# A change to a kernel

A Trainium2 kernel in Tile. Each change is traced through the code before it is run; then its result is given, and at the end why.

## The inputs

From the reference program:

~~~python
D_MODEL = 1024
BATCH = 1
SEQ = 1024
DEPTH = 2
DEC_BATCH = 8
DEC_SEQ = 1
PAST_LEN = 1024
PAGE_SIZE = 128
N_META = 16
N_A = DEPTH // 2
N_B = DEPTH - N_A
POOL_WINDOWS = (2, 4, 8, 16)
N_POOL_GROUPS = len(POOL_WINDOWS)
POOL_GC = D_MODEL // N_POOL_GROUPS
MAX_POOL = max(POOL_WINDOWS)
POOL_STATE = MAX_POOL - 1
HEAD_DIM = 64
N_HEADS = D_MODEL // HEAD_DIM
N_KV_HEADS = 4
GROUP = N_HEADS // N_KV_HEADS
KV_DIM = N_KV_HEADS * HEAD_DIM
WINDOW = 128
BLOCK = 128
ATTN_SCALE = HEAD_DIM ** -0.5
D_FF = 2816
CONV_W = 3
ALPHA = (2.0 * DEPTH) ** 0.25
BETA = (8.0 * DEPTH) ** -0.25
LN_EPS = 1e-5
NEG = -1e30
kernel_name = "yoco_pool_swa_sink_convffn_step"
_drawn_inputs = setup_inputs
def setup_inputs(seed: int = 0) -> dict:
    key = jax.random.key(seed)
    ks = jax.random.split(key, 26)
    nrm = jax.random.normal
    f32 = jnp.float32
    kv_col_scale = jnp.concatenate([jnp.ones((KV_DIM,), f32), jnp.full((KV_DIM,), BETA, f32)])
    return {
        "x_prompt": nrm(ks[0], (BATCH, SEQ, D_MODEL), f32),
        "x_sample": nrm(ks[1], (DEC_BATCH, DEC_SEQ, D_MODEL), f32),
        "state_pool": nrm(ks[2], (N_A, DEC_BATCH, POOL_STATE, D_MODEL), f32),
        "state_conv": nrm(ks[3], (DEPTH, DEC_BATCH, CONV_W - 1, D_FF), f32),
        "state_k_win": nrm(ks[4], (DEC_BATCH, WINDOW, N_KV_HEADS, HEAD_DIM), f32),
        "state_v_win": nrm(ks[5], (DEC_BATCH, WINDOW, N_KV_HEADS, HEAD_DIM), f32),
        "meta_tokens": nrm(ks[6], (N_META, D_MODEL), f32),
        "pool_w": nrm(ks[7], (N_A, N_POOL_GROUPS, POOL_GC, POOL_GC), f32) * (POOL_GC ** -0.5) * BETA,
        "pool_scale": 1.0 + 0.1 * nrm(ks[8], (N_A, D_MODEL), f32),
        "w_kv": nrm(ks[9], (D_MODEL, 2 * KV_DIM), f32) * (D_MODEL ** -0.5) * kv_col_scale,
        "b_kv": 0.02 * nrm(ks[10], (2 * KV_DIM,), f32),
        "attn_w_q": nrm(ks[11], (N_B, D_MODEL, N_HEADS * HEAD_DIM), f32) * (D_MODEL ** -0.5),
        "attn_b_q": 0.02 * nrm(ks[12], (N_B, N_HEADS * HEAD_DIM), f32),
        "attn_sinks": 0.5 * nrm(ks[13], (N_B, N_HEADS), f32),
        "attn_w_o": nrm(ks[14], (N_B, N_HEADS * HEAD_DIM, D_MODEL), f32) * ((N_HEADS * HEAD_DIM) ** -0.5) * BETA,
        "attn_b_o": 0.02 * nrm(ks[15], (N_B, D_MODEL), f32),
        "ffn_w_in": nrm(ks[16], (DEPTH, D_MODEL, 2 * D_FF), f32) * (D_MODEL ** -0.5),
        "ffn_conv_w": nrm(ks[17], (DEPTH, CONV_W, D_FF), f32) * (CONV_W ** -0.5),
        "ffn_conv_b": 0.02 * nrm(ks[18], (DEPTH, D_FF), f32),
        "ffn_w_out": nrm(ks[19], (DEPTH, D_FF, D_MODEL), f32) * (D_FF ** -0.5) * BETA,
        "ln_mix_g": 1.0 + 0.05 * nrm(ks[20], (DEPTH, D_MODEL), f32),
        "ln_mix_b": 0.02 * nrm(ks[21], (DEPTH, D_MODEL), f32),
        "ln_ffn_g": 1.0 + 0.05 * nrm(ks[22], (DEPTH, D_MODEL), f32),
        "ln_ffn_b": 0.02 * nrm(ks[23], (DEPTH, D_MODEL), f32),
    }
def setup_inputs(seed=0):
    import zlib
    import numpy as np
    out = dict(_drawn_inputs(seed))
    spreads = {}
    factors = {'meta_tokens': 4.21,
     'attn_b_q': 64.0,
     'attn_sinks': 41.341,
     'attn_b_o': 3.982,
     'ffn_conv_b': 8.0}
    for name, (base, spread) in spreads.items():
        noise = np.random.default_rng([zlib.crc32(name.encode()), seed]).standard_normal(out[name].shape)
        drawn = base * np.exp(spread * noise) if base else spread * noise
        out[name] = __import__('jax').numpy.asarray(drawn.astype(out[name].dtype))
    for name, factor in factors.items():
        out[name] = (out[name] * factor).astype(out[name].dtype)
    return out
~~~

## The kernel

This version passes the check below.

~~~python
from contextlib import ExitStack, nullcontext
import concourse.bass as bass
import concourse.tile as tile
from concourse import mybir
from concourse._compat import with_exitstack
F32 = mybir.dt.float32
F32R = mybir.dt.float32r
AF = mybir.ActivationFunctionType
ALU = mybir.AluOpType
AX = mybir.AxisListType
P = 128
D = 1024
KT = D // P
SEQ = 1024
NMETA = 16
NS = 8
DFF = 2816
NF = DFF // P
ALPHA = 2.0 ** 0.5
EPS = 1e-5
NEG = -1e30
WINDOWS = (2, 4, 8, 16)
HALO = 16
CH = (2, 3, 3)
NCH = len(CH)
BLK0 = [sum(CH[:i]) for i in range(NCH)]
WP = [n * P for n in CH]
LEAD = [NMETA + NS] + [0] * (NCH - 1)
WX = [WP[i] + LEAD[i] for i in range(NCH)]
MOFF = NMETA - 2
NV = NS + 2
C_PSC = 0
C_LN = C_PSC + 8
C_CV = C_LN + 64
C_BQ = C_CV + 2 * 4 * NF
C_BK = C_BQ + 8
C_BO = C_BK + 2
NCOL = C_BO + 8
C_XS = 0
C_IC = C_XS + 8 * NS
C_SP = C_IC + 4 * NMETA
NCOL0 = C_SP + 4 * NS * 3
def r32(ap):
    return ap.bitcast(F32)
@with_exitstack
def trunk_kernel(ctx: ExitStack, tc: tile.TileContext, ins: dict, outs: dict):
    nc = tc.nc
    pool = ctx.enter_context(tc.tile_pool(name="sb", bufs=1))
    psum = ctx.enter_context(tc.tile_pool(name="ps", bufs=1, space=bass.MemoryType.PSUM))
    def bank(name, tag="mm"):
        return psum.tile([P, 512], F32, tag=tag, bufs=6 if tag == "mm" else 2, name=name)
    def tmp(shape, name, dt=F32):
        return pool.tile(shape, dt, tag="tmp", bufs=8, name=name)
    def ltmp(shape, name, dt=F32):
        return pool.tile(shape, dt, tag="lt", bufs=5, name=name)
    def tiny(shape, name):
        return pool.tile(shape, F32, tag="tiny", bufs=6, name=name)
    def hslot(shape, name, dt=F32R):
        return pool.tile(shape, dt, tag="h", bufs=12, name=name)
    cols = pool.tile([P, NCOL], F32, name="cols")
    ident = pool.tile([P, P], F32, name="ident")
    mask = pool.tile([P, 2, 256], F32, name="mask")
    nsink = pool.tile([P, 16], F32, name="nsink")
    sinkv = pool.tile([P, 2], F32, name="sinkv")
    ones = pool.tile([P, P], F32R, name="ones")
    epsc = pool.tile([P, 1], F32, name="epsc")
    cr = pool.tile([P, NF, NCH, 2], F32, name="carry")
    gs = pool.tile([P, NF, NS], F32, name="gs")
    pre = pool.tile([P, NF, NS], F32, name="pre")
    kb0 = pool.tile([P, 2, NMETA + NS], F32, name="kb0")
    q32 = pool.tile([P, 8, NV], F32, name="q32")
    def xh_tile(c, m, name, dt=F32R):
        return pool.tile([P, WX[c]], dt, tag=f"xh{c}_{m}", name=f"{name}{c}_{m}")
    xh = [[xh_tile(c, m, "xh") for m in range(KT)] for c in range(NCH)]
    xl = [pool.tile([P, KT, WX[c]], F32R, name=f"xl{c}") for c in range(NCH)]
    def col(i):
        return cols[:, i:i + 1]
    def load_w(src, name, tag="w", pieces=1, w=None):
        raw = pool.tile([P, 1024], F32, tag="raw", bufs=2, name=f"raw_{name}")
        nc.sync.dma_start(raw, src)
        if w is None:
            w = pool.tile([P, 2, 1024], F32R, tag=tag, bufs={"w": 4, "wo": 2}.get(tag, 1), name=f"w_{name}")
        n = 1024 // pieces
        for i in range(pieces):
            s = slice(i * n, (i + 1) * n)
            nc.scalar.copy(w[:, 0, s], raw[:, s])
            nc.gpsimd.tensor_tensor(w[:, 1, s], raw[:, s], r32(w[:, 0, s]), ALU.subtract)
        return w
    halves = tc.dram_tile([4, P, 2, 1024], F32, name="halves")
    def split_ahead():
        srcs = [ins["wk"][i] for i in range(2)] + [ins["wv"][:, 1024 * i:1024 * (i + 1)] for i in range(2)]
        for i, src in enumerate(srcs):
            for a, e in ((0, 384), (384, 768), (768, 1024)):
                lo = ltmp([P, e - a], f"sl{i}_{a}", F32R)
                nc.sync.dma_start(r32(lo), src[:, a:e])
                hi = ltmp([P, e - a], f"sh{i}_{a}", F32R)
                nc.scalar.copy(hi, r32(lo))
                nc.gpsimd.tensor_tensor(lo, r32(lo), r32(hi), ALU.subtract)
                nc.sync.dma_start(halves[i][:, 0, a:e], r32(hi))
                nc.sync.dma_start(halves[i][:, 1, a:e], r32(lo))
                yield
    def load_halves(i, name):
        w = pool.tile([P, 2, 1024], F32R, tag="w", bufs=4, name=f"w_{name}")
        nc.sync.dma_start(r32(w), halves[i])
        return w
    def mm3(out, wts, movs):
        n = len(wts)
        for k in range(n):
            (wh, wl), (mh, ml) = wts[k], movs[k]
            nc.tensor.matmul(out, lhsT=wh, rhs=mh, start=(k == 0), stop=False)
            nc.tensor.matmul(out, lhsT=wh, rhs=ml, start=False, stop=False)
            nc.tensor.matmul(out, lhsT=wl, rhs=mh, start=False, stop=(k == n - 1))
    def wparts(w, nk=KT):
        return [(w[:, 0, k * P:(k + 1) * P], w[:, 1, k * P:(k + 1) * P]) for k in range(nk)]
    def xparts(c, c0, c1):
        return [(xh[c][k][:, c0:c1], xl[c][:, k, c0:c1]) for k in range(KT)]
    def colsum(parts, W, name, on_pe, own=False, split=False, pairs=False, step=KT):
        ps = bank(f"ps_{name}", "ln")[:, :W]
        if on_pe:
            n = KT // 2 if pairs else KT
            for k in range(n):
                if pairs:
                    t = hslot([P, W], f"pr{k}_{name}", F32)
                    (nc.gpsimd if k < n // 2 else nc.vector).tensor_tensor(t, parts(2 * k), parts(2 * k + 1), ALU.add)
                else:
                    t = parts(k)
                nc.tensor.matmul(ps, lhsT=r32(ones), rhs=t, start=(k == 0), stop=(k == n - 1))
            return ps
        s = [None, None]
        for m in range(0, KT, 2):
            i = m // 2 % 2
            a, b = parts(m), parts(m + 1)
            eng = nc.vector if split and i else nc.gpsimd
            if s[i] is None:
                s[i] = a if own else ltmp([P, W], f"s{i}_{name}")
                eng.tensor_tensor(s[i], a, b, ALU.add)
            else:
                eng.tensor_tensor(s[i], s[i], a, ALU.add)
                eng.tensor_tensor(s[i], s[i], b, ALU.add)
            if (m + 2) % step == 0 and m + 2 < KT:
                yield
        s, s1 = s
        nc.gpsimd.tensor_tensor(s, s, s1, ALU.add)
        sh = ltmp([P, W], f"sh_{name}", F32R)
        sl = ltmp([P, W], f"sl_{name}", F32R)
        nc.scalar.copy(sh, s)
        nc.vector.tensor_tensor(sl, s, r32(sh), ALU.subtract)
        nc.tensor.matmul(ps, lhsT=ones, rhs=sh, start=True, stop=False)
        nc.tensor.matmul(ps, lhsT=ones, rhs=sl, start=False, stop=True)
        return ps
    def exp_tables():
        tc.keep_in_program_order(nc.scalar.preload_act_table_set("natural_log_exp_and_others"))
    marks = []
    def layer_norm(*args, **kw):
        for _ in ln_steps(*args, **kw):
            pass
    def ln_steps(z, W, lni, c, xo, name, out=None, on_pe=False, on_pool=(), lnexp=False, split=False, fin=False):
        again = isinstance(z, list)
        if not again:
            zt, z = z, [z[:, m, :] for m in range(KT)]
        mu = yield from colsum(lambda m: z[m], W, "mu" + name, on_pe, split=split, pairs=fin)
        yield
        def sq(m):
            zm = z[m]
            d = nc.vector.tensor_tensor(zm, zm, mu, ALU.subtract)
            if m == KT - 1:
                marks.append(d.ins)
            t = (hslot if fin else ltmp)([P, W], f"sq_{name}_{m}", F32)
            nc.scalar.activation(t, zm, AF.Square)
            return t
        var = yield from colsum(sq, W, "var" + name, on_pe, own=True, split=split, step=2 if again else KT)
        yield
        rstd = ltmp([P, W], f"rstd_{name}")
        if lnexp:
            nc.scalar.activation(rstd, var, AF.Ln, bias=epsc)
            nc.scalar.activation(rstd, rstd, AF.Exp, scale=-0.5)
        else:
            nc.scalar.activation(rstd, var, AF.Sqrt, bias=epsc)
            nc.vector.reciprocal(rstd, rstd)
        yield
        for m in range(KT):
            g, b = col(C_LN + 16 * lni + m), col(C_LN + 16 * lni + 8 + m)
            zm = z[m]
            y = ltmp([P, W], f"y_{name}_{m}") if again else zm
            if m in on_pool:
                nc.gpsimd.tensor_tensor(y, zm, rstd, ALU.mult)
                zm = y
                if again:
                    xh[c][m] = xh_tile(c, m, "xa")
                if fin:
                    nc.gpsimd.tensor_scalar(zm, zm, g, b, ALU.mult, ALU.add)
                else:
                    nc.scalar.activation(zm, zm, AF.Identity, bias=b, scale=g)
                if out is None:
                    h, l = xh[c][m][:, xo:xo + W], xl[c][:, m, xo:xo + W]
                    nc.scalar.copy(h, zm)
                    nc.gpsimd.tensor_tensor(l, zm, r32(h), ALU.subtract)
            else:
                nc.vector.scalar_tensor_tensor(y, zm, g, rstd, ALU.mult, ALU.mult)
                zm = y
                if again:
                    xh[c][m] = xh_tile(c, m, "xa")
                if out is not None:
                    nc.scalar.activation(zm, zm, AF.Identity, bias=b)
                else:
                    h, l = xh[c][m][:, xo:xo + W], xl[c][:, m, xo:xo + W]
                    nc.scalar.activation(h, zm, AF.Identity, bias=b)
                    nc.vector.scalar_tensor_tensor(l, zm, b, r32(h), ALU.add, ALU.subtract)
            if m % 2 == 1:
                if out is not None:
                    nc.sync.dma_start(out[:, m - 1:m + 1, :], zt[:, m - 1:m + 1, :])
                yield
    def acc_tile(c, W, name):
        return pool.tile([P, KT, W], F32, tag=f"acc{c}", name=name)
    def pool_raw(c, g):
        Wr = HALO + WP[c]
        r0 = NMETA + BLK0[c] * P
        raw = pool.tile([P, 2, Wr], F32, tag="wo" if g == 3 else "raw", bufs=2, name=f"praw{c}_{g}")
        nc.sync.dma_start(raw, ins["xq"][:, 2 * g:2 * g + 2, r0:r0 + Wr])
        return raw
    W0 = HALO + NMETA + WP[0]
    raw0 = pool.tile([P, KT, W0], F32, tag="acc1", name="raw0")
    pw = [hslot([P, 2, 2, P], f"pw{g}", F32) for g in range(4)]
    cols0 = ltmp([P, NCOL0], "cols0")
    spt = tmp([P, 4, NS, 15], "spt")
    for k0, k1 in ((0, 2), (6, 8)):
        nc.sync.dma_start(raw0[:, k0:k1], ins["xq"][:, k0:k1, :W0])
        if k0 == 0:
            nc.sync.dma_start(cols0, ins["cols0"])
            nc.sync.dma_start(pw[0], ins["pw"][:, :512])
            nc.sync.dma_start(pw[1], ins["pw"][:, 512:1024])
    nc.sync.dma_start(cols, ins["cols"])
    nc.sync.dma_start(raw0[:, 2:6], ins["xq"][:, 2:6, :W0])
    nc.sync.dma_start(spt, ins["sp"])
    nc.sync.dma_start(pw[2], ins["pw"][:, 1024:1536])
    nc.sync.dma_start(pw[3], ins["pw"][:, 1536:])
    xst = cols0[:, C_XS:C_XS + 8 * NS].rearrange("p (k s) -> p k s", s=NS)
    invc = cols0[:, C_IC:C_IC + 4 * NMETA].rearrange("p (g t) -> p g t", g=4)
    spl = cols0[:, C_SP:C_SP + 12 * NS].rearrange("p (k s r) -> p k s r", s=NS, r=3)
    nc.vector.memset(r32(ones), 1.0 / D)
    nc.vector.memset(epsc, EPS)
    def pool_chunk(c):
        W = WX[c]
        z = acc_tile(c, W, f"zp{c}")
        Ws = WP[c] + (NMETA if c == 0 else 0)
        p0 = HALO + Ws - WP[c]
        if c == 0:
            dsm = ltmp([P, KT, NS], "dsm")
        raws, curs, last = {}, {}, {}
        def sums(g):
            raws[g] = raw0[:, 2 * g:2 * g + 2, :] if c == 0 else pool_raw(c, g)
            for kk in range(2):
                k = 2 * g + kk
                mk = hslot if c and g == 3 else tmp
                bufs = [mk([P, HALO + Ws], f"pt{i}_{c}_{k}", F32) for i in range(1 if g == 0 else 2)]
                cur, sh, lo, i = raws[g][:, kk, :], 1, 0, 0
                while sh < WINDOWS[g]:
                    lo += sh
                    eng = nc.gpsimd if g == 3 or sh == 4 else nc.vector
                    eng.tensor_tensor(bufs[i][:, lo:], cur[:, lo:], cur[:, lo - sh:HALO + Ws - sh], ALU.add)
                    cur, sh, i = bufs[i], sh * 2, 1 - i
                curs[k] = cur
        def rest(g):
            w, raw = WINDOWS[g], raws[g]
            dt = hslot([P, 2, W], f"pd{c}_{g}", F32)
            ks = slice(2 * g, 2 * g + 2)
            for kk in range(2):
                x, cur = raw[:, kk, :], curs[2 * g + kk]
                if c == 0:
                    nc.vector.tensor_tensor(dt[:, kk, :NMETA], cur[:, HALO:HALO + NMETA], invc[:, g, :], ALU.mult)
                    nc.vector.tensor_tensor(dt[:, kk, :NMETA], dt[:, kk, :NMETA], x[:, HALO:HALO + NMETA], ALU.subtract)
                last[g] = nc.vector.scalar_tensor_tensor(dt[:, kk, LEAD[c]:], cur[:, p0:], 1.0 / w, x[:, p0:], ALU.mult, ALU.subtract).ins
            if c == 0:
                if w == 2:
                    nc.vector.tensor_tensor(dsm[:, ks], spl[:, ks, :, 2], xst[:, ks], ALU.add)
                else:
                    st = spl[:, ks] if g == 1 else spt[:, 2 * g - 4:2 * g - 2, :, 16 - w:]
                    nc.vector.tensor_reduce(dsm[:, ks], st, AX.X, ALU.add)
                    nc.vector.tensor_tensor(dsm[:, ks], dsm[:, ks], xst[:, ks], ALU.add)
                nc.vector.scalar_tensor_tensor(dt[:, :, NMETA:NMETA + NS], dsm[:, ks], 1.0 / w, xst[:, ks], ALU.mult, ALU.subtract)
            yield
            nc.scalar.mul(z[:, ks, LEAD[c]:], raw[:, :, p0:], ALPHA)
            if c == 0:
                nc.scalar.mul(z[:, ks, :NMETA], raw[:, :, HALO:HALO + NMETA], ALPHA)
                nc.scalar.mul(z[:, ks, NMETA:NMETA + NS], xst[:, ks], ALPHA)
            for e in range(2):
                m = 2 * g + e
                ps = bank(f"pp{c}_{m}")[:, :W]
                for kk in range(2):
                    nc.tensor.matmul(ps, lhsT=pw[g][:, kk, e, :], rhs=dt[:, kk, :], start=(kk == 0), stop=(kk == 1))
                nc.vector.scalar_tensor_tensor(z[:, m, :], ps, col(C_PSC + m), z[:, m, :], ALU.mult, ALU.add)
        sums(3)
        for g in range(4):
            with tc.issue_after(last[g - 1]) if c == 0 and g else nullcontext():
                if g < 3:
                    sums(g)
                r = rest(g)
                next(r)
            next(r, 0)
        return z
    def cvc(L, j, f):
        return C_CV + (L * 4 + j) * NF + f
    def ffn_pre(L):
        st = pool.tile([P, NF, 2, NS], F32, tag="tmp", bufs=8, name=f"st{L}")
        nc.sync.dma_start(st, ins["sc"][L])
        def bc(j):
            return cols[:, cvc(L, j, 0):cvc(L, j, 0) + NF].rearrange("p (f o) -> p f o", o=1).broadcast_to([P, NF, NS])
        nc.gpsimd.tensor_tensor(pre, st[:, :, 0, :], bc(0), ALU.mult)
        nc.gpsimd.tensor_tensor(pre, pre, bc(3), ALU.add)
        nc.gpsimd.tensor_tensor(st[:, :, 1, :], st[:, :, 1, :], bc(1), ALU.mult)
        nc.gpsimd.tensor_tensor(pre, pre, st[:, :, 1, :], ALU.add)
    silu = []
    def ffn(L, first_w):
        gx0 = [0 if L == 0 or c else MOFF for c in range(NCH)]
        ux0 = [0 if L == 0 or c else NMETA for c in range(NCH)]
        lead = [WX[c] - ux0[c] - WP[c] for c in range(NCH)]
        UW = [WX[c] - ux0[c] for c in range(NCH)]
        wg, wu = first_w
        hts, wos, acc = {}, {}, {}
        def ffn1(f, c, wg, wu):
            W, WG, n = UW[c], WX[c] - gx0[c], WP[c]
            pg = bank(f"pg{L}_{f}_{c}")[:, :WG]
            mm3(pg, wparts(wg), xparts(c, gx0[c], WX[c]))
            pu = bank(f"pu{L}_{f}_{c}")[:, :W]
            mm3(pu, wparts(wu), xparts(c, ux0[c], WX[c]))
            w0, w1, w2, b = (col(cvc(L, j, f)) for j in range(4))
            ct = tmp([P, W], f"c{L}_{f}_{c}")
            if c == 0 and L == 0:
                ns = NMETA + n
                g = tmp([P, 2 + ns], f"g{L}_{f}_{c}")
                nc.gpsimd.memset(g[:, 0:2], 0.0)
                nc.scalar.copy(g[:, 2:2 + NMETA], pg[:, :NMETA])
                nc.scalar.copy(gs[:, f, :], pg[:, NMETA:NMETA + NS])
                nc.scalar.copy(g[:, 2 + NMETA:], pg[:, NMETA + NS:])
                t1 = tmp([P, ns], f"t{L}_{f}_{c}")
                nc.gpsimd.tensor_scalar(t1, g[:, 0:ns], w0, b, ALU.mult, ALU.add)
                nc.vector.scalar_tensor_tensor(t1, g[:, 1:1 + ns], w1, t1, ALU.mult, ALU.add)
                nc.vector.scalar_tensor_tensor(ct[:, :NMETA], g[:, 2:2 + NMETA], w2, t1[:, :NMETA], ALU.mult, ALU.add)
                nc.vector.scalar_tensor_tensor(ct[:, NMETA + NS:], g[:, 2 + NMETA:], w2, t1[:, NMETA:], ALU.mult, ALU.add)
            else:
                ns = n
                g = tmp([P, 2 + n], f"g{L}_{f}_{c}")
                if c == 0:
                    nc.scalar.copy(g[:, 0:2], pg[:, 0:2])
                    nc.scalar.copy(gs[:, f, :], pg[:, 2:2 + NS])
                else:
                    nc.gpsimd.tensor_copy(g[:, 0:2], cr[:, f, c - 1, :])
                nc.scalar.copy(g[:, 2:], pg[:, WG - n:])
                cc = ct[:, lead[c]:]
                nc.gpsimd.tensor_scalar(cc, g[:, 0:n], w0, b, ALU.mult, ALU.add)
                nc.vector.scalar_tensor_tensor(cc, g[:, 1:1 + n], w1, cc, ALU.mult, ALU.add)
                nc.vector.scalar_tensor_tensor(cc, g[:, 2:], w2, cc, ALU.mult, ALU.add)
            nc.gpsimd.tensor_copy(cr[:, f, c, :], g[:, ns:ns + 2])
            if c == 0:
                nc.vector.scalar_tensor_tensor(ct[:, lead[0] - NS:lead[0]], gs[:, f, :], w2, pre[:, f, :], ALU.mult, ALU.add)
            silu.append(nc.scalar.activation(ct, ct, AF.Silu).ins)
            nc.vector.tensor_tensor(ct, ct, pu, ALU.mult)
            ht = hslot([P, 2, W], f"h{L}_{f}_{c}")
            nc.scalar.copy(ht[:, 0, :], ct)
            nc.vector.tensor_tensor(ht[:, 1, :], ct, r32(ht[:, 0, :]), ALU.subtract)
            hts[f, c] = ht
        def ffn2(gi, c):
            fs = (2 * gi, 2 * gi + 1)
            W = UW[c]
            if gi == 0:
                acc[c] = acc_tile(c, W, f"acc{L}_{c}")
            for m in range(KT):
                ps = bank(f"po{L}_{gi}_{c}_{m}")[:, :W]
                wts = [(wos[f][:, 0, m * P:(m + 1) * P], wos[f][:, 1, m * P:(m + 1) * P]) for f in fs]
                mm3(ps, wts, [(hts[f, c][:, 0, :], hts[f, c][:, 1, :]) for f in fs])
                a = acc[c][:, m, :]
                if gi == 0:
                    h, l = r32(xh[c][m][:, ux0[c]:]), r32(xl[c][:, m, ux0[c]:])
                    nc.vector.scalar_tensor_tensor(a, h, ALPHA, ps, ALU.mult, ALU.add)
                    nc.vector.scalar_tensor_tensor(a, l, ALPHA, a, ALU.mult, ALU.add)
                else:
                    nc.vector.tensor_tensor(a, a, ps, ALU.add)
        def ffn2_last(gi, c):
            f0, f1 = 2 * gi, 2 * gi + 1
            W, n, done = UW[c], 4, {}
            def part(m, f, start):
                if start:
                    done[m] = bank(f"po{L}_{gi}_{c}_{m}")[:, :W]
                ms = slice(m * P, (m + 1) * P)
                ht = hts[f, c]
                for i, (s, t) in enumerate(((0, 0), (0, 1), (1, 0))):
                    nc.tensor.matmul(done[m], lhsT=wos[f][:, s, ms], rhs=ht[:, t, :], start=(start and i == 0), stop=(not start and i == 2))
            for m in range(n):
                part(m, f0, True)
            for m in range(KT):
                if m >= n:
                    part(m, f0, True)
                part(m, f1, False)
                nc.vector.tensor_tensor(acc[c][:, m, :], acc[c][:, m, :], done[m], ALU.add)
        def ffn_ln(c):
            o0 = 0 if c == 0 else NS + BLK0[c] * P
            fin = L == 1 and c == NCH - 1
            return ln_steps(acc[c], UW[c], 2 * L + 1, c, ux0[c], f"f{L}{c}", out=outs["yT"][:, :, o0:o0 + UW[c]] if L == 1 else None,
                            on_pe=fin, on_pool=(6, 7), lnexp=c >= NCH - 2, split=True, fin=fin)
        def load_wo(f, tag="wo"):
            wos[f] = load_w(ins["wout"][L, f], f"wo{L}_{f}", tag)
        def load_in(f, tag="w"):
            return load_w(ins["win"][L, f], f"g{L}_{f}", tag), load_w(ins["win"][L, NF + f], f"u{L}_{f}", tag)
        win = {0: first_w, 1: load_in(1), 2: load_in(2, "wo")}
        for c in range(NCH):
            for f in range(3):
                ffn1(f, c, *win[f])
        win[3] = load_in(3)
        load_wo(0)
        load_wo(1)
        gi = 0
        ahead = split_ahead() if L == 0 else iter(())
        for f in range(3, NF - 2):
            win[f + 1] = load_in(f + 1)
            for c in range(NCH):
                ffn1(f, c, *win[f])
                if c == 1 and f > 4:
                    with tc.issue_after(silu[-1]):
                        next(ahead, 0)
            if f == 3 or f % 2 == 0:
                for c in range(NCH):
                    ffn2(gi, c)
                gi += 1
                load_wo(2 * gi)
                load_wo(2 * gi + 1)
        win[NF - 1] = load_in(NF - 1)
        lns = []
        for c in range(NCH):
            ffn1(NF - 2, c, *win[NF - 2])
            if c == 0:
                for cc in range(NCH):
                    ffn2(gi, cc)
                load_wo(NF - 2)
                load_wo(NF - 1)
            ffn1(NF - 1, c, *win[NF - 1])
            if c == NCH - 1:
                exp_tables()
                for _ in lns[0]:
                    if L == 1:
                        break
            ffn2_last(gi + 1, c)
            lns = lns + [ffn_ln(c)]
            if c == NCH - 2:
                for _ in range(2):
                    next(lns[-1])
            else:
                if L == 1 and c == NCH - 1:
                    next(lns[1])
                    next(lns[1])
                    with tc.issue_after(marks[-1]):
                        for _ in lns[0]:
                            pass
                for _ in lns[-1]:
                    pass
                lns = []
        nc.sync.dma_start(outs["ncp"][L], cr[:, :, NCH - 1, :])
        nc.sync.dma_start(outs["ncs"][L], gs)
    first = None
    exp_tables()
    for c in range(NCH):
        z = pool_chunk(c)
        layer_norm(z, WX[c], 0, c, 0, f"m0{c}", on_pe=(c < 2), on_pool=(6, 7), lnexp=True)
        if c == 1:
            first = (load_w(ins["win"][0, 0], "g0_0"), load_w(ins["win"][0, NF], "u0_0"))
            ffn_pre(0)
    for t, n in ((ident, "ident"), (mask, "mask"), (nsink, "sinkb")):
        nc.sync.dma_start(t, ins[n])
    nc.sync.dma_start(sinkv[:80], ins["sinkv"])
    nc.gpsimd.tensor_scalar(nsink, nsink, -1.0, None, ALU.mult)
    ffn(0, first)
    nc.sync.dma_start(outs["npp"], ins["xtail"])
    nc.sync.dma_start(outs["nps"][:, :14 * D], ins["spn"][:, D:])
    nc.sync.dma_start(outs["nps"][:, 14 * D:], ins["xsn"])
    nc.sync.dma_start(outs["nco"], ins["sco"])
    nc.sync.dma_start(outs["kold"], ins["kn"][:, 256:])
    nc.sync.dma_start(outs["vold"], ins["vn"][:, 256:])
    KS = [pool.tile([P, 2, 9 * P], F32R, tag="wo", bufs=2, name=f"KS{c}") for c in range(2)]
    V0 = pool.tile([P, 1 + CH[0], 2, 256], F32R, tag="acc0", name="V0")
    V1 = pool.tile([P, 8 - CH[0], 2, 256], F32R, tag="acc2", name="V1")
    def vblk(b):
        return V0[:, b] if b <= CH[0] else V1[:, b - 1 - CH[0]]
    bvb = hslot([P, 256], "bvb", F32)
    nc.sync.dma_start(bvb, ins["bv"])
    wk = [load_halves(i, f"wk{i}") for i in range(2)]
    wv = [load_halves(2 + i, f"wv{i}") for i in range(2)]
    for i in range(2):
        nc.gpsimd.memset(r32(KS[i][:, :, :P]), 0.0)
    nc.gpsimd.memset(r32(V0[:, 0]), 0.0)
    def proj_k(c, i):
        ps = bank(f"pk{c}_{i}")[:, :WX[c]]
        mm3(ps, wparts(wk[i]), xparts(c, 0, WX[c]))
        b = col(C_BK + i)
        if c == 0:
            n0 = LEAD[0]
            nc.scalar.activation(kb0[:, i, :n0], ps[:, :n0], AF.Identity, bias=b)
        d0 = P + BLK0[c] * P
        segs = [(LEAD[c], WX[c], d0)] + ([(0, LEAD[0], 0)] if c == 0 else [])
        for a, e, o in segs:
            for hf in range(2):
                rs, os_ = slice(64 * hf, 64 * hf + 64), slice(64 - 64 * hf, 128 - 64 * hf)
                hi = KS[i][rs, hf, o:o + e - a]
                nc.scalar.activation(hi, ps[rs, a:e], AF.Identity, bias=b[rs])
                nc.vector.scalar_tensor_tensor(KS[i][os_, hf, o:o + e - a], ps[rs, a:e], b[rs], r32(hi), ALU.add, ALU.subtract)
        if c == NCH - 1:
            kt = tmp([P, P], f"kout{i}")
            nc.scalar.activation(kt, ps[:, WX[c] - P:], AF.Identity, bias=b)
            nc.sync.dma_start(outs["kp"][:, i, :], kt)
    vb0 = ltmp([P, 256], "vb0")
    def proj_v(c):
        blks = ([(0, 0, LEAD[0])] if c == 0 else []) + [(1 + BLK0[c] + j, LEAD[c] + j * P, P) for j in range(CH[c])]
        for bi, x0, M in blks:
            ps = bank(f"pv{bi}")
            n = 0
            for k in range(KT):
                w = wv[k // 4]
                ws = slice((k % 4) * 256, (k % 4 + 1) * 256)
                for xx, s in ((xh[c][k], 0), (xl[c][:, k], 0), (xh[c][k], 1)):
                    nc.tensor.matmul(ps[:M, :256], lhsT=xx[:, x0:x0 + M], rhs=w[:, s, ws], start=(n == 0), stop=(n == 3 * KT - 1))
                    n += 1
            v = vb0 if bi == 0 else tmp([P, 256], f"v{bi}")
            vt = vblk(bi)
            nc.vector.tensor_tensor(v[:M], ps[:M, :256], bvb[:M], ALU.add)
            nc.scalar.copy(vt[:M, 0, :], v[:M])
            nc.vector.tensor_tensor(vt[:M, 1, :], v[:M], r32(vt[:M, 0, :]), ALU.subtract)
            if bi == 8:
                nc.sync.dma_start(outs["vp"], v)
            yield
    O = {}
    class Q:
        def __init__(self, c, t, w):
            self.c, self.t, self.x0 = c, t, (MOFF if c == 0 else 0)
            self.W, self.n, self.done = WX[c] - self.x0, WP[c], 0
            self.ps = bank(f"pq{c}_{t}")[:, :self.W]
            self.q1 = hslot([P, 2, self.n], f"q1_{c}_{t}")
            self.q2 = hslot([P, 2, self.n], f"q2_{c}_{t}")
            self.w = w
        def slice(self, upto):
            mv = xparts(self.c, self.x0, WX[self.c])
            wt = wparts(self.w)
            for n in range(self.done, upto):
                k, i = divmod(n, 3)
                nc.tensor.matmul(self.ps, lhsT=wt[k][i // 2], rhs=mv[k][i % 2], start=(n == 0), stop=(n == 3 * KT - 1))
            self.done = upto
            if upto == 3 * KT:
                self.finish()
        def finish(self):
            ps, t = self.ps, self.t
            b = col(C_BQ + t)
            if self.c == 0:
                nc.scalar.activation(q32[:, t, :], ps[:, :NV], AF.Identity, bias=b)
            pq = ps[:, self.W - self.n:]
            for i in range(2):
                rs, os_ = slice(64 * i, 64 * i + 64), slice(64 - 64 * i, 128 - 64 * i)
                hi = self.q1[rs, i, :]
                nc.scalar.activation(hi, pq[rs], AF.Identity, bias=b[rs])
                nc.sync.dma_start(r32(self.q2[os_, i, :]), r32(hi))
            for i in range(2):
                rs, os_ = slice(64 * i, 64 * i + 64), slice(64 - 64 * i, 128 - 64 * i)
                hi, lo = self.q1[rs, i, :], self.q2[rs, i, :]
                nc.vector.scalar_tensor_tensor(lo, pq[rs], b[rs], r32(hi), ALU.add, ALU.subtract)
                nc.sync.dma_start(r32(self.q1[os_, i, :]), r32(lo))
    def att_s(u, q):
        c, t, j = u
        ps = bank(f"s{c}_{t}_{j}")
        e = tmp([P, 2, 257], f"e{c}_{t}_{j}")
        mx = tiny([P, 2, 2], f"mx{c}_{t}_{j}")
        kb = BLK0[c] + j
        for i in range(2):
            o = ps[:, 256 * i:256 * i + 256]
            kk = KS[t // 4][:, i, kb * P:kb * P + 256]
            nc.tensor.matmul(o, lhsT=q.q1[:, i, j * P:(j + 1) * P], rhs=kk, start=True, stop=False)
            nc.tensor.matmul(o, lhsT=q.q2[:, i, j * P:(j + 1) * P], rhs=kk, start=False, stop=True)
        ns = nsink[:, 2 * t:2 * t + 2]
        nc.gpsimd.tensor_copy(e[:, :, 256], ns)
        for i in range(2):
            nc.vector.tensor_tensor_reduce(e[:, i, :256], ps[:, 256 * i:256 * i + 256], mask[:, 0 if kb == 0 else 1, :], -0.125,
                                           ns[:, i:i + 1], ALU.add, ALU.min, mx[:, 0, i:i + 1])
            nc.scalar.activation(e[:, i, :], e[:, i, :], AF.Exp, bias=mx[:, 0, i:i + 1], scale=-1.0, accum_out=mx[:, 1, i:i + 1])
        nc.vector.reciprocal(mx[:, 1, :], mx[:, 1, :])
        for i in range(2):
            nc.vector.tensor_scalar(e[:, i, :256], e[:, i, :256], mx[:, 1, i:i + 1], None, ALU.mult)
        return e
    def att_t(u, e):
        c, t, j = u
        tp = bank(f"tp{c}_{t}_{j}")
        for k in range(2):
            for i in range(2):
                nc.tensor.transpose(out=tp[:, k * 256 + i * P:k * 256 + (i + 1) * P], in_=e[:, i, k * P:(k + 1) * P], identity=ident)
        ph, pl = (ring[:, k, :] for k in next(slots))
        nc.scalar.copy(ph, tp)
        nc.vector.tensor_tensor(pl, tp, r32(ph), ALU.subtract)
        return ph, pl
    def att_v(u, ph, pl):
        c, t, j = u
        kb = BLK0[c] + j
        vs = slice((t // 4) * P, (t // 4 + 1) * P)
        if j == 0:
            O[c, t] = hslot([P, 2, WP[c] + (NV if c == 0 else 0)], f"o{c}_{t}")
        o = O[c, t]
        av = bank(f"av{c}_{t}_{j}")[:, :256]
        n = 0
        for k in range(2):
            V = vblk(kb + k)
            for s, p_ in ((0, ph), (0, pl), (1, ph)):
                nc.tensor.matmul(av, lhsT=V[:, s, vs], rhs=p_[:, k * 256:(k + 1) * 256], start=(n == 0), stop=(n == 5))
                n += 1
        a = (NV if c == 0 else 0) + j * P
        parts = [(slice(64 * i, 64 * i + 64), av[64 * i:64 * i + 64, i * P:(i + 1) * P]) for i in range(2)]
        for rs, src in parts:
            nc.scalar.copy(o[rs, 0, a:a + P], src)
        for rs, src in parts:
            nc.vector.tensor_tensor(o[rs, 1, a:a + P], src, r32(o[rs, 0, a:a + P]), ALU.subtract)
    def load_state(i):
        kv = pool.tile([P, 2, NS, P], F32, tag="w", bufs=4, name=f"kv{i}")
        nc.sync.dma_start(kv[:, 0], ins["kst"][i])
        nc.sync.dma_start(kv[:, 1], ins["vst"][i])
        nc.gpsimd.tensor_copy(kv[:, 0, :, 0], kb0[:, i, NMETA:NMETA + NS])
        nc.sync.dma_start(kv[0:1, 1, :, :], vb0[NMETA:NMETA + NS, i * P:(i + 1) * P])
        return kv
    def att_virtual(i, kv):
        NR = NV * 8
        kst, vst = kv[:, 0], kv[:, 1]
        qb = tmp([P, NV, 8], f"qb{i}")
        nc.gpsimd.memset(qb, 0.0)
        for hf in range(2):
            rs = slice(64 * hf, 64 * hf + 64)
            nc.vector.tensor_copy(qb[rs, :, 4 * hf:4 * hf + 4], q32[rs, 4 * i:4 * i + 4, :].rearrange("p g v -> p v g"))
        yield
        ps = bank(f"vs{i}")
        vmask = tmp([P, P], f"vmask{i}")
        nc.sync.dma_start(vmask[:NR], ins["vmask"])
        nc.tensor.matmul(ps[:NMETA, :16], lhsT=kb0[:, i, :NMETA], rhs=qb[:, :2, :], start=True, stop=True)
        for v in range(2, NV):
            nc.tensor.matmul(ps[:, v * 8:v * 8 + 8], lhsT=kst[:, v - 2, :], rhs=qb[:, v, :], start=True, stop=True)
        st = tmp([P, NR], f"vst{i}")
        nc.gpsimd.memset(st[:, :16], 0.0)
        nc.vector.tensor_copy(st[:NMETA, :16], ps[:NMETA, :16])
        nc.vector.tensor_copy(st[:, 16:], ps[:, 16:NR])
        yield
        tp = bank(f"vt{i}")
        nc.tensor.transpose(out=tp[:NR, :P], in_=st, identity=ident)
        e = tmp([P, P], f"ve{i}")
        mx = tiny([P, 4], f"vm{i}")
        sk = sinkv[:NR, i:i + 1]
        nc.vector.tensor_tensor_reduce(e[:NR], tp[:NR, :P], vmask[:NR], 0.125, sk, ALU.add, ALU.max, mx[:NR, 0:1])
        nc.gpsimd.tensor_scalar(mx[:NR, 1:2], mx[:NR, 0:1], -1.0, None, ALU.mult)
        nc.scalar.activation(e[:NR], e[:NR], AF.Exp, bias=mx[:NR, 1:2], accum_out=mx[:NR, 2:3])
        nc.scalar.activation(mx[:NR, 3:4], sk, AF.Exp, bias=mx[:NR, 1:2])
        nc.gpsimd.tensor_tensor(mx[:NR, 2:3], mx[:NR, 2:3], mx[:NR, 3:4], ALU.add)
        nc.vector.reciprocal(mx[:NR, 2:3], mx[:NR, 2:3])
        nc.vector.tensor_scalar(e[:NR], e[:NR], mx[:NR, 2:3], None, ALU.mult)
        yield
        tp2 = bank(f"vt2{i}")
        nc.tensor.transpose(out=tp2[:, :NR], in_=e[:NR], identity=ident[:NR, :NR])
        pt = tmp([P, NR], f"vp{i}")
        nc.vector.tensor_copy(pt, tp2[:, :NR])
        yield
        av = bank(f"vav{i}")
        nc.tensor.matmul(av[:, :16], lhsT=vb0[:NMETA, i * P:(i + 1) * P], rhs=pt[:NMETA, :16], start=True, stop=True)
        for v in range(2, NV):
            nc.tensor.matmul(av[:, v * 8:v * 8 + 8], lhsT=vst[:, v - 2, :], rhs=pt[:, v * 8:v * 8 + 8], start=True, stop=True)
        avr = av[:, :NR].rearrange("p (v g) -> p v g", g=8)
        for g in range(4):
            for hf in range(2):
                rs = slice(64 * hf, 64 * hf + 64)
                o = O[0, 4 * i + g]
                nc.scalar.copy(o[rs, 0, :NV], avr[rs, :, 4 * hf + g])
                nc.vector.tensor_tensor(o[rs, 1, :NV], avr[rs, :, 4 * hf + g], r32(o[rs, 0, :NV]), ALU.subtract)
    def o_weights(c, half, mp):
        return load_w(ins["wo"][half, mp], f"wo_{c}_{half}_{mp}", pieces=2)
    def o_piece(c, half, m, w, z):
        x0 = MOFF if c == 0 else 0
        W = WX[c] - x0
        ps = bank(f"pz{c}_{half}_{m}", "ln")[:, :W]
        o = (m % 2) * 512
        wts = [(w[:, 0, o + k * P:o + (k + 1) * P], w[:, 1, o + k * P:o + (k + 1) * P]) for k in range(4)]
        mm3(ps, wts, [(O[c, 4 * half + t][:, 0, :], O[c, 4 * half + t][:, 1, :]) for t in range(4)])
        if half == 0:
            y = tmp([P, W], f"zx{c}_{m}")
            nc.scalar.activation(y, r32(xh[c][m][:, x0:]), AF.Identity, bias=col(C_BO + m), scale=ALPHA)
            nc.vector.scalar_tensor_tensor(y, r32(xl[c][:, m, x0:]), ALPHA, y, ALU.mult, ALU.add)
            z.append(xh_tile(c, m, "z", F32)[:, :W])
            nc.vector.tensor_tensor(z[m], y, ps, ALU.add)
        else:
            nc.vector.tensor_tensor(z[m], z[m], ps, ALU.add)
    def later_kv():
        vals = (None for c in range(1, NCH) for _ in proj_v(c))
        next(vals)
        yield
        for i in range(2):
            proj_k(2, i)
            yield
        for _ in vals:
            yield
    for i in range(2):
        proj_k(0, i)
    for _ in proj_v(0):
        pass
    for i in range(2):
        proj_k(1, i)
    heads = [(c, t) for c in range(NCH) for t in range(8)]
    ring = pool.tile([P, 6, 512], F32R, tag="acc1", name="ring")
    slots = iter([(k, k + 1) for _ in range(64) for k in (4, 0, 2)])
    early = ring[:, :4, :].rearrange("p (a b) c -> p a (b c)", a=2)
    wq = {0: load_w(ins["wq"][0], "wq0", pieces=2, w=early)}
    qs = {heads[0]: Q(0, 0, wq[0])}
    qs[heads[0]].slice(24)
    fill = later_kv()
    next(fill)
    nc.sync.dma_start(outs["knew"], kb0[:, :, NMETA:NMETA + NS])
    nc.sync.dma_start(outs["vnew"], vb0[NMETA:NMETA + NS, :])
    exp_tables()
    LAG_T, LAG_V = 3, 5
    units = [(c, t, j) for c, t in heads for j in range(CH[c])]
    es, pts, side, jobs = {}, {}, [], []
    for c in range(NCH):
        base = units.index((c, 0, 0))
        for half, at in ((0, base + 6 * CH[c] + 3), (1, base + 8 * CH[c] + LAG_V)):
            jobs += [(at + m, c, half, m) for m in range(KT)]
    wo, za, lns = {}, {}, []
    def want_wo(i):
        if i < len(jobs) and jobs[i][1:] not in wo:
            _, c, half, m = jobs[i]
            w = o_weights(c, half, m // 2)
            wo[c, half, m], wo[c, half, m + 1] = w, w
    def run_job(i):
        _, c, half, m = jobs[i]
        if (half, m) == (0, 0):
            za[c] = []
        o_piece(c, half, m, wo[c, half, m], za[c])
        if (half, m) == (1, KT - 1):
            lns.append(ln_steps(za[c], WX[c] - (MOFF if c == 0 else 0), 2, c, MOFF if c == 0 else 0, f"m1{c}", lnexp=True, on_pool=(1, 3, 5, 7)))
    ji = 0
    for n in range(len(units) + LAG_V + 1):
        if n < len(units):
            c, t, j = units[n]
            h = heads.index((c, t))
            if h + 1 < len(heads):
                nc_, nt_ = heads[h + 1]
                if j == 0:
                    wq[h + 1] = load_w(ins["wq"][nt_], f"wq{h + 1}", pieces=2, w=early if h == 0 else None)
                    qs[nc_, nt_] = Q(nc_, nt_, wq[h + 1])
                if c == 0 and j == 0 and t in (3, 5):
                    kv = load_state(t // 4)
                qs[nc_, nt_].slice(24 * (j + 1) // CH[c])
            if c == 0 and j == 0 and t in (3, 7):
                side.append((n, att_virtual(t // 4, kv)))
            es[n] = att_s(units[n], qs[c, t])
        if 0 <= n - LAG_T < len(units):
            pts[n - LAG_T] = att_t(units[n - LAG_T], es.pop(n - LAG_T))
        if 0 <= n - LAG_V < len(units):
            att_v(units[n - LAG_V], *pts.pop(n - LAG_V))
        next(fill, 0)
        if n % 3 == 0:
            for g in lns:
                next(g, 0)
        for n0, g in list(side):
            if (n - n0 < 3 or n - n0 >= LAG_V + 1) and next(g, 0) == 0:
                side.remove((n0, g))
        if ji < len(jobs) and n >= jobs[ji][0] - 3:
            want_wo(ji)
        if ji < len(jobs) and n >= jobs[ji][0]:
            want_wo(ji + 1)
            want_wo(ji + 2)
            run_job(ji)
            ji += 1
    first = None
    while ji < len(jobs):
        want_wo(ji)
        want_wo(ji + 2)
        if ji == len(jobs) - 4:
            first = (load_w(ins["win"][1, 0], "g1_0"), load_w(ins["win"][1, NF], "u1_0"))
        run_job(ji)
        ji += 1
    for g in lns:
        for _ in g:
            pass
    ffn_pre(1)
    ffn(1, first)
_OUTS = {
    "yT": (P, KT, NS + SEQ), "npp": (15, D), "nps": (NS, 15 * D), "ncp": (2, P, NF, 2), "ncs": (2, P, NF, NS),
    "nco": (2 * NS, DFF), "kold": (NS, 127 * 256), "vold": (NS, 127 * 256), "kp": (P, 2, P), "vp": (P, 256),
    "knew": (P, 2, NS), "vnew": (NS, 256),
}
def _lay_out(inputs):
    import numpy as np
    a = {k: np.asarray(v) for k, v in inputs.items()}
    f = np.float32
    o = {}
    def fm(x):
        return x.T.reshape(-1, P, x.shape[0]).transpose(1, 0, 2)
    xp, xs, meta = a["x_prompt"][0], a["x_sample"][:, 0], a["meta_tokens"]
    o["xq"] = fm(np.concatenate([np.zeros((HALO, D), f), meta, xp], 0))
    sp = a["state_pool"][0]
    spf = sp.reshape(NS, 15, KT, P).transpose(3, 2, 0, 1)
    o["sp"] = spf[:, 4:]
    o["spn"] = sp.reshape(NS, 15 * D)
    o["xsn"] = xs
    o["xtail"] = xp[-15:]
    o["sc"] = a["state_conv"].reshape(2, NS, 2, NF, P).transpose(0, 4, 3, 2, 1)
    o["sco"] = a["state_conv"][:, :, 1].reshape(2 * NS, DFF)
    o["kst"] = a["state_k_win"].transpose(2, 3, 0, 1).reshape(2, P, NS, P)
    o["vst"] = a["state_v_win"].reshape(NS, P, 2, P).transpose(2, 1, 0, 3)
    o["kn"] = a["state_k_win"].reshape(NS, P * 256)
    o["vn"] = a["state_v_win"].reshape(NS, P * 256)
    o["pw"] = a["pool_w"][0].reshape(4, 2, P, 256).transpose(2, 0, 1, 3).reshape(P, 2048)
    wkv = a["w_kv"]
    o["wk"] = wkv[:, :256].reshape(KT, P, 2, P).transpose(2, 1, 0, 3).reshape(2, P, 1024)
    o["wv"] = wkv[:, 256:].reshape(KT, P, 256).transpose(1, 0, 2).reshape(P, 2048)
    wq = a["attn_w_q"][0].reshape(KT, P, 2, 2, 4, 64)
    o["wq"] = wq.transpose(2, 4, 1, 0, 3, 5).reshape(8, P, 1024)
    wo = a["attn_w_o"][0].reshape(2, 2, 4, 64, KT, P)
    wo = wo.transpose(0, 4, 1, 3, 2, 5).reshape(2, 4, 2, P, 4, P)
    o["wo"] = wo.transpose(0, 1, 3, 2, 4, 5).reshape(2, 4, P, 1024)
    o["win"] = a["ffn_w_in"].reshape(2, KT, P, 2 * NF, P).transpose(0, 3, 2, 1, 4).reshape(2, 2 * NF, P, 1024)
    o["wout"] = a["ffn_w_out"].reshape(2, NF, P, 1024)
    bq = a["attn_b_q"][0].reshape(2, 2, 4, 64).transpose(1, 3, 0, 2).reshape(P, 8)
    def pc(v):
        return v.reshape(-1, P).T
    parts = [pc(a["pool_scale"][0])]
    for L in range(2):
        parts += [pc(a["ln_mix_g"][L]), pc(a["ln_mix_b"][L]), pc(a["ln_ffn_g"][L]), pc(a["ln_ffn_b"][L])]
    for L in range(2):
        parts += [pc(a["ffn_conv_w"][L, j]) for j in range(3)] + [pc(a["ffn_conv_b"][L])]
    parts += [bq, pc(a["b_kv"][:256]), pc(a["attn_b_o"][0])]
    o["cols"] = np.concatenate(parts, 1)
    o["bv"] = np.broadcast_to(a["b_kv"][256:], (P, 256))
    sk = a["attn_sinks"][0].reshape(2, 2, 4)
    o["sinkb"] = np.broadcast_to(sk.transpose(0, 2, 1).reshape(16), (P, 16))
    o["sinkv"] = np.broadcast_to(sk.reshape(2, 8).T[None], (NV, 8, 2)).reshape(NV * 8, 2)
    i, j = np.arange(P)[:, None], np.arange(P)[None, :]
    cur = j <= i
    first = (j < NMETA) & (j - NMETA > i - P)
    m = np.stack([np.concatenate([first, cur], 1), np.concatenate([j > i, cur], 1)], 1)
    o["mask"] = np.where(m, f(0), f(NEG))
    vm = np.ones((NV, 8, P), bool)
    vm[0] = np.arange(P) < NMETA - 1
    vm[1] = np.arange(P) < NMETA
    o["vmask"] = np.where(vm.reshape(NV * 8, P), f(0), f(NEG))
    t = np.arange(NMETA) + 1
    invc = np.broadcast_to(np.stack([f(1) / np.minimum(w, t).astype(f) for w in WINDOWS]).reshape(1, -1), (P, 4 * NMETA))
    o["cols0"] = np.concatenate([fm(xs).reshape(P, -1), invc, spf[:, :4, :, 12:].reshape(P, -1)], 1)
    o["ident"] = np.eye(P, dtype=f)
    return {k: np.ascontiguousarray(v) for k, v in o.items()}
def kernel(**inputs):
    import numpy as np
    import concourse.bacc as _bacc
    from concourse.bass_utils import run_bass_kernel_spmd as _run
    nc = _bacc.Bacc("TRN2", target_bir_lowering=False, num_devices=1, dynamic_dma_scratch_size=1024)
    arrays = _lay_out(inputs)
    ins = {k: nc.dram_tensor(f"in_{k}", v.shape, F32, kind="ExternalInput").ap() for k, v in arrays.items()}
    outs = {k: nc.dram_tensor(f"out_{k}", s, F32, kind="ExternalOutput").ap() for k, s in _OUTS.items()}
    with tile.TileContext(nc, schedule_with_timeline_sim=True) as tc:
        trunk_kernel(tc, ins, outs)
    res = _run(nc, [{f"in_{k}": v for k, v in arrays.items()}], core_ids=[0]).results[0]
    r = {k: res[f"out_{k}"] for k in _OUTS}
    y = r["yT"].transpose(2, 1, 0).reshape(NS + SEQ, D)
    ncp = r["ncp"].transpose(0, 3, 2, 1).reshape(2, 1, 2, DFF)
    ncn = r["ncs"].transpose(0, 3, 2, 1).reshape(2, NS, 1, DFF)
    nco = r["nco"].reshape(2, NS, 1, DFF)
    kp = r["kp"].transpose(2, 1, 0).reshape(1, P, 4, 64)
    vp = r["vp"].reshape(1, P, 4, 64)
    knew = r["knew"].transpose(2, 1, 0).reshape(NS, 1, 4, 64)
    vnew = r["vnew"].reshape(NS, 1, 4, 64)
    return (
        np.ascontiguousarray(y[NS:].reshape(1, SEQ, D)), np.ascontiguousarray(y[:NS].reshape(NS, 1, D)),
        r["npp"].reshape(1, 1, 15, D), r["nps"].reshape(1, NS, 15, D),
        np.ascontiguousarray(ncp), np.concatenate([nco, ncn], 2),
        np.ascontiguousarray(kp), vp,
        np.concatenate([r["kold"].reshape(NS, 127, 4, 64), knew], 1),
        np.concatenate([r["vold"].reshape(NS, 127, 4, 64), vnew], 1),
    )
~~~

## The check

Each version is built for the chip and then run in the instruction-level simulator with its race detector on. The run must end, and the outputs must be finite and agree with the reference within bounds. A version can fail by a data race, a semaphore race, a deadlock, NaN or inf, wrong values, a read of memory that it has not written, or a refusal by the build. The simulator fills memory that was never written with NaN and refuses most reads of bytes that still belong to an earlier tile. Tile gives a tile its slot at its first write; tiles of one tag take their slots in the order in which the code first writes them, while other ready work may be reordered; a deadlock over slots is found when the kernel is built.

## Change 1, to the kernel above

~~~diff
--- before.py
+++ after.py
@@ -396,7 +396,7 @@
             o0 = 0 if c == 0 else NS + BLK0[c] * P
             fin = L == 1 and c == NCH - 1
             return ln_steps(acc[c], UW[c], 2 * L + 1, c, ux0[c], f"f{L}{c}", out=outs["yT"][:, :, o0:o0 + UW[c]] if L == 1 else None,
-                            on_pe=fin, on_pool=(6, 7), lnexp=c >= NCH - 2, split=True, fin=fin)
+                            on_pe=fin, on_pool=() if fin else (6, 7), lnexp=c >= NCH - 2, split=True, fin=fin)
         def load_wo(f, tag="wo"):
             wos[f] = load_w(ins["wout"][L, f], f"wo{L}_{f}", tag)
         def load_in(f, tag="w"):
@@ -684,13 +684,13 @@
         else:
             nc.vector.tensor_tensor(z[m], z[m], ps, ALU.add)
     def later_kv():
-        vals = (None for c in range(1, NCH) for _ in proj_v(c))
-        next(vals)
+        for _ in proj_v(1):
+            pass
         yield
         for i in range(2):
             proj_k(2, i)
             yield
-        for _ in vals:
+        for _ in proj_v(2):
             yield
     for i in range(2):
         proj_k(0, i)
@@ -715,8 +715,8 @@
     es, pts, side, jobs = {}, {}, [], []
     for c in range(NCH):
         base = units.index((c, 0, 0))
-        for half, at in ((0, base + 6 * CH[c] + 3), (1, base + 8 * CH[c] + LAG_V)):
-            jobs += [(at + m, c, half, m) for m in range(KT)]
+        jobs += [(base + 6 * CH[c] + 2 + m, c, 0, m) for m in range(KT)]
+        jobs += [(base + 8 * CH[c] + LAG_V + 3 * m // 2, c, 1, m) for m in range(KT)]
     wo, za, lns = {}, {}, []
     def want_wo(i):
         if i < len(jobs) and jobs[i][1:] not in wo:
~~~

### Trace

1. Hunks in order.
 - `ffn_ln`: `on_pool` becomes `()` for the last layer norm only (L=1, c=2). Row tiles 6 and 7 of `acc[2]` change engines.
 - `later_kv`: all three `proj_v(1)` blocks (bi 3..5) run in the first `next(fill)`. Then come `proj_k(2, i)` and `proj_v(2)`. Touches V1, `mm` banks, `v{bi}` in "tmp".
 - `jobs`: half 0 starts at base+6·CH+2 instead of +3. Half 1 is spaced by 3m//2. Touches "w", "raw", "h", "xh", "ln" and "lt" lifetimes.

2. Final layer norm, m=6,7. They take the else branch: `nc.vector.scalar_tensor_tensor(y, zm, g, rstd, ...)`, then `nc.scalar.activation(zm, zm, AF.Identity, bias=b)`. Here `y = zm` is a slice of `acc[2]` in SBUF, and g, b are [P,1] columns. This is z·g·rstd + b, the same value, and it is what m=0..5 already do. `out[:, 6:8]` is stored afterwards from `zt`. No new tile.

3. `later_kv`. Are wv and bvb ready, and V1 still free? `wv` and `bvb` are loaded before the loops, and V1 (b=3..8) is first read by c=1 units. Each block's bank and `v` tile end with their own block. Fill now ends its work at n=4 instead of n=6: n=0,1 `proj_k(2)`, n=2..4 `proj_v(2)`. The four wk/wv slots of "w" free no later than before: wk after n=1, wv after n=4. wq2 (n=2) and wq3 (n=4) fit in the wk slots.

4. Job times. c=0 (base 0): half 0 at 14..21. Half 1 m=0 is due at 21, but one job runs per trip, so m=0,1 run at 22,23, then 24,25,27,28,30,31. c=1 (base 16): 36..43, then 45..55. c=2 (base 40): 60..67, then m=0 at 69. The loop stops at 69 and seven jobs remain, so `ji == len(jobs) - 4` is still met at 44.

5. Is O complete at 14? O[0,3] last gets `att_v` at n=7+5=12. Virtual 0 starts at n=6 and is called at 6,7,8,12,13; its fifth call, at 13, writes `o[rs, :, :NV]`. So 14 is one trip later. Virtual 1 starts at 14 and ends at 21, before half 1 at 22. For c=1, O[1,3] ends at 31+1+5-1=32 at the latest, before 36; half 1 at 45 follows unit 39+5=44.

6. Does `z.append(xh_tile(c, m, "z", F32)...)` take an xh slot while Q(c,7) still reads it? Q(c,7) is sliced during head (c,6). c=0: n=12,13, job at 14. c=1: n=34,35,36, job at 36; c=2: 58,59,60, job at 60. In the same trip `qs[nc_, nt_].slice(24 * (j + 1) // CH[c])` reaches 24 before `run_job(ji)` further down. All readers therefore precede the new tile, with no trip to spare.

7. "w" has 4 slots. n=11: kv0, kv1, wq6, wo0. n=12: wq7 takes wq6's, finished at 11. n=14: wq8 takes wq7's, wo1 takes kv0's (last read at 13). n=16: kv1, wq9, wo1, wo2. n=20: kv1, wq10, wo3 and half 1's first. kv1 ends at 21. Never five. In the tail, two wo plus the two `first` tiles make four.

8. "h" has 12 slots; stretched half 1 keeps O[c,4..7] longer. n=21: O[0,0..7], q(1,1), q(1,2) make 12; `att_s` then finishes q(1,1), before O[1,0] is written. n=30: four O[0], three O[1] and four q make 11, and O[1,3] follows the release. O[0,4..7] free at 31, O[1,4] comes at 33. n=42: seven O[1] and four q, then O[1,7] after a release. O[1,4..7] end at 55; n=54 holds 11, and q(2,6) at 57 finds room.

9. Layer norms. c=0 steps at 33,36,...,60 as earlier. c=1 moves from 54 to 57. At 57: rstd of c=0 plus s0, sh, sl make 4 of 5 "lt"; the y tiles of that trip are consumed first. vb0 in "lt" ends at 21. "ln" banks: c=1's mu plus one job bank; at 69 var replaces mu and stays through the seven tail jobs, leaving one bank for them. They serialise, and the final loop over `lns` comes after.

10. "tmp" has 8: at n=14,15 there are up to four e, qb, vmask, st and the job's y. `att_t` drops an e before vmask and st coincide, and qb's last read stands before st's first write, so in code order six is the peak.

11. No fault found. Riskiest is the z tile over xh at n=36 and n=60, closed by `slice` standing ahead of `run_job` in the trip. The forecast is a pass.

Verdict before the run: it passes the check (chance of passing: 88 in 100).

### Result

The version passed the check.

## Why change 1 passed

A near version deadlocked:

~~~text
DeadlockException: Deadlock detected!
Tile w_wq2_8176 (needed by I-8177, InstTensorCopy from kernel.py::86) is waiting for a slot of tag 'w' of pool 'sb' (bufs=4); all of that tag's slots are held by w_wk0_7745, w_wk1_7747, w_wv0_7749, w_wv1_7751.
Tile raw_wq4_8475 (needed by I-8476, InstDMACopy from kernel.py::80) is waiting for a slot of tag 'raw' of pool 'sb' (bufs=2); all of that tag's slots are held by raw_wq2_8174, raw_wq3_8318.
If the tiles on a line above must be live at the same time, raise bufs= for their tag or give some of them another tag.
  line 852, in kernel: with tile.TileContext(nc, schedule_with_timeline_sim=True) as tc:
~~~

From that version to this one:

~~~diff
--- before.py
+++ after.py
@@ -686,5 +686,6 @@
     def later_kv():
         for _ in proj_v(1):
-            yield
+            pass
+        yield
         for i in range(2):
             proj_k(2, i)
~~~

The tightest place is tag "w". `bufs={"w": 4, "wo": 2}` gives four slots, and wk0, wk1, wv0 and wv1 fill them when the unit loop starts. wq0 and wq1 go into `early`, so wq2, loaded at n=2, is the first to need one of the four. wk0 is last read by `proj_k(2, 0)`.

In the passing version the fill call before the loop runs all of `proj_v(1)`. n=0 and n=1 then run the two `proj_k(2, i)`. Both wk slots are therefore released by code that stands before the wq2 load.

In the near version `proj_v(1)` yields after each block, at the early call, n=0 and n=1. `proj_k(2, 0)` falls at n=2, after the wq2 load and `slice(12)` in that trip. The message shows w_wq2 waiting with wk0, wk1, wv0 and wv1 holding every slot. raw_wq2 and raw_wq3 then hold "raw", which stops wq4.

The message does not name the link that closes the cycle. Likely it is tag "mm": bank pk2_0 is first written after pq0_2 in the code, and pq0_2 needs wq2. The deciding rule, that tiles of one tag are first written in code order, comes from the stated rules of the check; the slot holders come from the message.

On a chip. No chip run of this version is shown, and a pass in the simulator leaves that open.

The trace in hindsight. The forecast was right. Step 3 decided it: "wk after n=1" and "wq2 (n=2)" are the dates that the near version breaks. It left out the link through the "mm" banks, and step 11 ranked the z tile over xh as riskier.

One step has a false sum. Step 5 writes "31+1+5-1=32", which is 36; the last unit of head (1,3) is n=27, and 27+5=32, so its conclusion stands. The recounted job trips, "h" counts and layer-norm trips agree with the code.

The pass settles the doubts over the "w", "h" and "lt" slots and over z at n=36 and n=60.

To carry over. When a change moves yields in a generator that fills a loop, find the trip of the last read of each weight tile it holds, and check that it stands in the code before the first write of the tile that needs that slot, including through banks of a shared tag.
